# A change to a kernel

A Trainium2 kernel in raw Bass. Each change is traced through the code before it is run; then its result is given, and at the end why.

## The inputs

From the reference program:

~~~python
D_MODEL = 1024
BATCH = 1
SEQ = 512
DEPTH = 2
CTX_LEN = 256
GRID_W = 64
N_MOD = 9
D_FF = 2816
POOL_WINDOWS = (2, 4, 8, 16)
POOL_GROUP = 64
POOL_WIDTH = POOL_GROUP * len(POOL_WINDOWS)
MLA_HEADS = 4
MLA_NOPE = 64
MLA_ROPE = 32
MLA_V = 64
MLA_Q_RANK = 384
MLA_KV_RANK = 256
MLA_WIDTH = MLA_HEADS * MLA_V
DIFF_HEADS = 4
DIFF_DIM = 64
DIFF_V = 2 * DIFF_DIM
DIFF_WIDTH = DIFF_HEADS * DIFF_V
MIX_WIDTH = POOL_WIDTH + MLA_WIDTH + DIFF_WIDTH
IN_POOL = POOL_WIDTH
IN_MLA = MLA_Q_RANK + MLA_KV_RANK + MLA_ROPE
IN_DIFF = 3 * DIFF_HEADS * 2 * DIFF_DIM
IN_WIDTH = IN_POOL + IN_MLA + IN_DIFF
ROPE_BASE = 10000.0
Q_BLOCK = 128
EPS = 1e-6
kernel_name = "hymba_pool_mla_diff_macaron"
F32 = jnp.float32
_drawn_inputs = setup_inputs
def setup_inputs(seed: int = 0) -> dict:
    key = jax.random.key(seed)
    ks = iter(jax.random.split(key, 32))
    def nrm(shape, scale):
        return jax.random.normal(next(ks), shape, F32) * scale
    def gain(shape):
        return 1.0 + nrm(shape, 0.02)
    L = DEPTH
    return {
        "x": nrm((BATCH, SEQ, D_MODEL), 1.0),
        "c": nrm((BATCH, D_MODEL), 1.0),
        "ctx": nrm((BATCH, CTX_LEN, D_MODEL), 1.0),
        "c_ctx": nrm((D_MODEL,), 1.0),
        "w_mod": nrm((L, D_MODEL, N_MOD * D_MODEL), 0.5 * D_MODEL ** -0.5),
        "b_mod": nrm((L, N_MOD * D_MODEL), 0.01),
        "ffn1_norm": gain((L, D_MODEL)),
        "ffn1_w1": nrm((L, D_MODEL, D_FF), D_MODEL ** -0.5),
        "ffn1_w3": nrm((L, D_MODEL, D_FF), D_MODEL ** -0.5),
        "ffn1_w2": nrm((L, D_FF, D_MODEL), D_FF ** -0.5),
        "mix_norm": gain((L, D_MODEL)),
        "w_in": nrm((L, D_MODEL, IN_WIDTH), D_MODEL ** -0.5),
        "w_out": nrm((L, MIX_WIDTH, D_MODEL), MIX_WIDTH ** -0.5),
        "pool_w": nrm((L, len(POOL_WINDOWS), POOL_GROUP, POOL_GROUP), POOL_GROUP ** -0.5),
        "pool_scale": 1.0 + nrm((L, POOL_WIDTH), 0.1),
        "mla_q_norm": gain((L, MLA_Q_RANK)),
        "mla_w_uq": nrm((L, MLA_Q_RANK, MLA_HEADS * (MLA_NOPE + MLA_ROPE)), MLA_Q_RANK ** -0.5),
        "mla_kv_norm": gain((L, MLA_KV_RANK)),
        "mla_w_ukv": nrm((L, MLA_KV_RANK, MLA_HEADS * (MLA_NOPE + MLA_V)), MLA_KV_RANK ** -0.5),
        "diff_lambda": nrm((L, 4, DIFF_DIM), 0.1),
        "diff_subln": gain((L, DIFF_V)),
        "ffn2_norm": gain((L, D_MODEL)),
        "ffn2_w1": nrm((L, D_MODEL, D_FF), D_MODEL ** -0.5),
        "ffn2_w3": nrm((L, D_MODEL, D_FF), D_MODEL ** -0.5),
        "ffn2_w2": nrm((L, D_FF, D_MODEL), D_FF ** -0.5),
        "final_norm": gain((D_MODEL,)),
    }
def setup_inputs(seed=0):
    import zlib
    import numpy as np
    out = dict(_drawn_inputs(seed))
    spreads = {}
    factors = {'b_mod': 3.601,
     'ffn1_norm': 8.0,
     'mix_norm': 8.0,
     'pool_scale': 2.881,
     'mla_q_norm': 8.0,
     'mla_w_uq': 3.284,
     'mla_kv_norm': 8.0,
     'diff_lambda': 8.0,
     'diff_subln': 42.873,
     'ffn2_norm': 8.0,
     'final_norm': 7.956}
    for name, (base, spread) in spreads.items():
        noise = np.random.default_rng([zlib.crc32(name.encode()), seed]).standard_normal(out[name].shape)
        drawn = base * np.exp(spread * noise) if base else spread * noise
        out[name] = __import__('jax').numpy.asarray(drawn.astype(out[name].dtype))
    for name, factor in factors.items():
        out[name] = (out[name] * factor).astype(out[name].dtype)
    return out
~~~

## The kernel

This version passes the check below. Parts that the changes do not touch are left out, as marked.

~~~python
import math
from contextlib import ExitStack
import numpy as np
import concourse.bass as bass
from concourse import mybir
P = 128
D, SEQ, CTX, DEPTH = 1024, 512, 256, 2
TOK = SEQ + CTX
BLK = 512
TAIL = 320
SHIFT_AT = TOK
GRID_W = 64
ROWS = SEQ // GRID_W
N_MOD = 9
D_FF = 2816
KD = D // P
# ... lines 17 to 20 left out
HEADS = 4
# ... lines 22 to 24 left out
DIFF_V = 2 * DDIM
# ... lines 26 to 31 left out
UNITS_MOD = N_MOD * KD
PRO_UNITS = 2 * KD
MOD_T = 2
MOD_W = MOD_T * P
MOD_CUT = 6
# ... lines 37 to 42 left out
T_POOL, T_Q, T_KV, T_KR, T_DQ, T_DK, T_DV, T_IN = 0, 2, 5, 7, 8, 12, 16, 20
M_POOL, M_MLA, M_DIFF = 0, 2, 4
SC_MLA = (NOPE + ROPE) ** -0.5
SC_DIFF = DDIM ** -0.5
LAM_INIT = [0.8 - 0.6 * math.exp(-0.3 * i) for i in range(DEPTH)]
G_FFN1, G_MIX, G_FFN2, G_POOL, G_QN, G_KVN, G_SUB, G_LAYER = 0, 8, 16, 24, 26, 29, 31, 32
G_FINAL = DEPTH * G_LAYER
G_ROWS = G_FINAL + KD
# ... lines 51 to 56 left out
    sweeps, base = [], 0
    def add(layer, what, n, kt, ctx, arg=0):
# ... lines 59 to 90 left out
def ends_step(w):
    return w["what"] == "out" or w["what"].endswith("_down") and w["arg"] == GROUPS - 1
# ... lines 93 to 111 left out
N_PIECES = [len(pieces_of(i)) for i in range(DEPTH)]
# ... lines 113 to 115 left out
def units_before(w, what):
    return sum(v["n"] for v in plan_sweeps() if v["base"] < w["base"] and v["what"].endswith(what))
# ... lines 118 to 123 stand in the diff
N_COUNTS = ROWS + GRID_W + CTX
def build(nc, t, out):
    SWEEPS = plan_sweeps()
    with ExitStack() as stack:
        def sb(name, cols, dt=F32, parts=P):
            return stack.enter_context(nc.sbuf_tensor(name, [parts, cols], dt))
        def sem(name):
            return stack.enter_context(nc.semaphore(name))
        def overlay(*specs):
            with ExitStack() as s:
                return [s.enter_context(nc.sbuf_tensor(n, [P, c], dt)) for n, c, dt in specs]
# ... lines 135 to 138 left out
        ident = sb("ident", P)
        ones = sb("ones", P)
        fold = sb("fold", 32)
        mod = sb("mod", DEPTH * UNITS_MOD * 2)
        b_mod = sb("b_mod", DEPTH * UNITS_MOD)
        gains = sb("gains", G_ROWS)
        silu_c = sb("silu_c", KD * 2)
        scale_a = sb("scale_a", KD * 2)
        bias = [sb(f"bias{i}", 2) for i in range(2)]
# ... lines 148 to 152 left out
        eps_col = sb("eps_col", 1)
# ... lines 154 to 158 left out
        rstd = sb("rstd", TOK)
        buf = [sb(f"buf{i}", TOK) for i in range(4)]
        act_buf, hid_buf, sq = buf[0], buf[1], buf[2:4]
        x_sum = buf[0]
# ... lines 163 to 168 left out
        pool_a, pool_b = overlay(("pool_a", 2 * TOK, F32), ("pool_b", 2 * TOK, F32))
        v_tok = sb("v_tok", (TOK // P) * 512)
        sb("to_line", 160)
        pro_scale, = overlay(("pro_scale", KD * D, F32))
        (_, wq_n, wq_r, _, mla_x, wk_n, wk_v, cos_m, sin_m, _, perm_m) = overlay(
# ... lines 174 to 179 stand in the diff
        x_tok, pro_shift, c_rows, rows, lam_row, silu_wide, scale_row = overlay(
            ("x_tok", (TOK // P) * D, F32), ("pro_shift", KD * D, F32), ("c_rows", P, F32), ("rows", 3 * P, F32),
            ("lam_row", DEPTH * 4 * DDIM, F32), ("silu_wide", KD * 32, F32), ("scale_row", D, F32))
        mod_rows = [x_tok[:, 0:D], scale_row]
        lam_prod = buf[0]
# ... lines 185 to 191 left out
        pair = [stack.enter_context(nc.psum_tensor(f"pair{i}", [P, 1024], F32)) for i in range(4)]
# ... lines 193 to 196 left out
        pair_free = [sem(f"pair_free{s}") for s in range(2)]
        krope_full = sem("krope_full")
        c_full = sem("c_full")
        c_done = sem("c_done")
        small_full = sem("small_full")
# ... lines 202 to 208 left out
        cols_done = sem("cols_done")
        ones_ready = sem("ones_ready")
        cols_out = sem("cols_out")
        lam_out = sem("lam_out")
        wide_zero = sem("wide_zero")
# ... lines 214 to 216 left out
        silu_ready = sem("silu_ready")
# ... lines 218 to 220 left out
        fold_full = sem("fold_full")
# ... lines 222 to 226 left out
        xsq_ready = sem("xsq_ready")
        xsum_ready = sem("xsum_ready")
        xsum_done = sem("xsum_done")
        log_ready = sem("log_ready")
        std_ready = sem("std_ready")
# ... lines 232 to 236 left out
        n_ready = sem("n_ready")
# ... lines 238 to 281 left out
        scaled = sem("scaled")
        turned_diff = sem("turned_diff")
# ... lines 284 to 291 stand in the diff
            L, what = w["layer"], w["what"]
            if what.endswith("_up"):
# ... lines 294 to 310 left out
        def tile(tensor, k, n=TOK, at=0):
            return tensor[:, bass.ds(k * TOK + at, n)]
# ... lines 313 to 333 left out
        def mla_q(h, n, at=0):
            return tile(proj, T_Q + h if h < 3 else T_KR, n, at)[0:NOPE + ROPE, :]
        def mla_k(h, n, at=0):
            return (tile(proj, T_KV + h, n, at) if h < 2 else tile(mla_x, h - 2, n, at))[0:NOPE + ROPE, :]
        def mod_col(L, chunk):
            return (L * UNITS_MOD + chunk * KD) * 2
        def slot(c, s):
            i = 2 * (c % N_SLOT) + s if s < 2 else 2 * N_SLOT + c % N_SLOT
            return slice(i, i + 1)
        def acc_mla(L, c):
# ... lines 344 to 349 stand in the diff
            return tile(proj, T_DQ + h, n, at)
        def o_mla_at(h, at, n=P):
            return tile(proj, T_Q + h // 2 * 2, n, at)
# ... lines 353 to 356 left out
        def _(sp):
            sp.dma_start(c_rows[0:KD, :], as_rows(t["c"][0])).then_inc(c_full, 16)
            sp.dma_start(c_rows[KD:2 * KD, :], as_rows(t["c_ctx"])).then_inc(c_full, 16)
            sp.dma_start(ident[:, :], t["k_ident"]).then_inc(c_full, 16)
            def load_x(a):
                src = t["x"][0][a * P:(a + 1) * P, :] if a < SEQ // P else t["ctx"][0][a * P - SEQ:(a + 1) * P - SEQ, :]
                sp.dma_start(x_tok[:, a * D:(a + 1) * D], src).then_inc(x_full[a], 16)
            def load_first_mod(m, dst):
                wm = t["w_mod"][0].rearrange("(k p) c -> p k c", p=P)
                for k in range(0, KD, KD // 2):
                    sp.dma_start(dst[:, k * D:(k + KD // 2) * D].rearrange("p (k c) -> p k c", c=D),
                                 wm[:, k:k + KD // 2, m * D:(m + 1) * D]).then_inc(pro_full[m][k // (KD // 2)], 16)
            def load_unit(w, i, s, first):
                if not (first and w["base"] == 0):
                    sp.wait_ge(lo_ready[s], w["base"] + i)
# ... lines 372 to 377 left out
                else:
                    sp.dma_start(dst, cols(w, i, s)).then_inc(raw_full[s], 16)
# ... lines 380 to 414 left out
            for q, w in enumerate(SWEEPS):
# ... lines 416 to 445 left out
                if w["what"] == "in" and w["arg"] == 0:
                    sp.dma_start(pool_inv, t["k_pool_inv"]).then_inc(counts_full, 16)
                if w["what"] == "in" and w["arg"] == 6:
                    sp.wait_ge(poolw_zero, w["layer"] + 1)
# ... lines 450 to 453 left out
                if w["what"] == "in" and w["arg"] == T_DV:
# ... lines 455 to 457 left out
                    for s in range(2):
                        sp.wait_ge(unit_done[s], w["base"] + w["n"])
# ... lines 460 to 466 left out
                    for dst, name in ((perm_m, "k_perm_m"), (cos_m, "k_cos_m"), (sin_m, "k_sin_m")):
                        sp.dma_start(dst[:, :], t[name]).then_inc(tabm_full, 16)
                    for k in range(QR // P):
                        sp.dma_start(wq_r[:, k * P:(k + 1) * P].rearrange("p (h c) -> p h c", h=HEADS),
                                     uq[:, k, :, NOPE:NOPE + ROPE]).then_inc(wq_full, 16)
# ... lines 472 to 491 stand in the diff
                if X_PAIR[n] in X_PAIR[:n]:
                    before = X_PAIR.index(X_PAIR[n])
# ... lines 494 to 496 left out
                elif X_PAIR[n] == 3:
                    pe.wait_ge(cols_out, 1)
# ... lines 499 to 504 left out
            def first_mod(m, src):
                pe.wait_ge(silu_ready, 2)
# ... lines 507 to 514 left out
            def mod_columns(m):
                pe.wait_ge(fold_full, 16 * 4)
# ... lines 517 to 522 left out
            def sum_stream(w_cols):
                cnt["x"] += 1
                if cnt["std"]:
                    pe.wait_ge(std_ready, cnt["std"])
                pe.wait_ge(xsum_ready, KD * cnt["x"])
                for a, m in halves(w_cols):
                    pe.matmul(pair[3][:, a:a + m], ones[:, :], x_sum[:, a:a + m], start=True, stop=False)
                pe.wait_ge(xsq_ready, KD * cnt["x"])
                for a, m in halves(w_cols):
                    mm = pe.matmul(pair[3][:, a:a + m], ones[:, :], sq[1][:, a:a + m], start=False, stop=True)
                mm.then_inc(xsum_done, 1)
                cnt["std"] += 1
# ... lines 535 to 542 left out
            def values_mla(L, c):
                h, at, k0, nk = steps_of(L)[c]
# ... lines 545 to 604 left out
            def unit(w, i, s, first):
                open_slot(w, i, s, first)
                for k in range(w["kt"]):
                    if first and s == 0:
                        if w["what"].endswith("_down"):
                            pe.wait_ge(h_ready, cnt["h"] + k + 1)
                        else:
                            norm_row(k)
                    row(w, k, s)
# ... lines 614 to 687 left out
            def last_pair(w):
                ends = (LAST_ROWS[0], LAST_ROWS[-1])
                open_slot(w, w["n"] - 1, 0, False)
                for n in range(KD + LAST_LAG):
# ... lines 692 to 694 left out
                        open_slot(w, w["n"] - 1, 1, False)
                    if n >= LAST_LAG:
# ... lines 697 to 702 stand in the diff
                pe.wait_ge(mod_out, cnt["mod"])
                n = w["n"]
                for j in range(4):
                    mm = pe.matmul(pair[2][32 * j:32 * (j + 1), 0:2 * MOD_T * n], fold[:, :],
# ... lines 707 to 709 left out
            def sweep(w, before):
# ... lines 711 to 716 left out
                else:
                    unit(w, 0, 0, True)
                    if starts_norm(w):
                        sum_stream(norm_width(w))
                    if before is not None and mod_tile(before) is not None:
                        mod_fold(before)
# ... lines 723 to 733 stand in the diff
                    cnt["batch"] += w["n"]
            def mixer(L):
                w_last = [w for w in SWEEPS if w["layer"] == L and w["what"] == "in"][-1]
                more = L < DEPTH - 1
                nq_all = TOK if more else SEQ
# ... lines 739 to 741 left out
                def task_start(a):
# ... lines 743 to 747 left out
                    elif TASKS[a][3] < 2:
                        pe.wait_ge(pair_free[TASKS[a][3]], w_last["base"] + w_last["n"])
# ... lines 750 to 812 left out
                def scores_mla(c):
                    h, at, k0, nk = steps[c]
# ... lines 815 to 830 left out
                def transposes_mla(c):
                    pe.wait_ge(exp_done[2], st0 + c + 1)
                    pe.wait_ge(pt_diff, st0 + c + 1)
                    for a in range(steps[c][3] // P):
                        mm = pe.transpose(pair[3][:, a * P:(a + 1) * P], p_m[:, a * P:(a + 1) * P], ident[:, :])
                    mm.then_inc(t_mla, 1)
                def values_diff(c):
                    h, at, k0, nk = steps[c]
# ... lines 839 to 851 left out
                for c in range(n_steps + 1):
                    if c < n_steps:
                        scores_diff(c)
                    if c:
                        transposes_diff(c - 1)
# ... lines 857 to 870 stand in the diff
                            turn_x(n)
                if w["what"] == "out":
                    mixer(w["layer"])
                sweep(w, SWEEPS[q - 1] if q else None)
                if w["what"] == "in" and w["arg"] == T_DV or w["what"].endswith("_up") and w["arg"] == 1:
# ... lines 876 to 896 stand in the diff
                                  ("diff_subln", G_SUB)):
                    v = as_rows(t[name][L])
                    r0 = L * G_LAYER + col
# ... lines 900 to 913 stand in the diff
                if is_krope(w, s):
                    act.wait_ge(krope_full, 16 * (HEADS - 1) * (w["layer"] + 1))
                if not (first and w["base"] == 0):
                    act.wait_ge(unit_done[s], w["base"] + i)
                act.copy(hi_w[s][:, 0:w["kt"] * P], raw_w[s][:, 0:w["kt"] * P]).then_inc(hi_ready[s], 1)
# ... lines 919 to 929 left out
            def latent_rstd(L):
# ... lines 931 to 937 left out
                act.activation(rs_q[:, 0:m], rs_q[:, 0:m], ACT.Exp, scale=-0.5).then_inc(lat_rstd, 1)
            def square_x(i, s, w_cols):
                act.wait_ge(xsum_ready, KD * cnt["x"] + 2 * i + s)
                act.activation(sq[s][:, 0:w_cols], tile(x, 2 * i + s, w_cols), ACT.Square).then_inc(xsq_ready, 1)
            def std(src, w_cols, n):
# ... lines 943 to 957 left out
            def x_out(n):
                act.wait_ge(xt_done, n + 1)
                act.copy(x_by_token(X_ORDER[n]), turned_x(n)).then_inc(xt_out[0], 1)
# ... lines 961 to 975 left out
            def norm_x(w_cols, w):
                if w is not None:
                    if late_rows(w) and w["base"]:
                        before = [v for v in SWEEPS if v["layer"] == w["layer"] and v["what"] == "out"][0]
                        freed = (KD - 1) * w["layer"]
                        act.wait_ge(row_freed, freed + 3)
                        shift_high(w)
                        for k, rows in enumerate((4, 5, 5, 6)):
                            act.wait_ge(row_freed, freed + rows)
                            high(k, w_cols)
                        split_hi(w, 0, 1, True)
                        act.wait_ge(row_freed, freed + 7)
                        high(4, w_cols)
                        high(5, w_cols)
                        finish(before, before["n"] - 1, 1)
                        act.wait_ge(unit_done[1], before["base"] + before["n"])
                        high(6, w_cols)
                        high(7, w_cols)
                        cnt["n"] += KD
                    elif w["base"] == 0:
                        for k in range(KD):
                            high_half(k, w_cols, 0)
                            if k == 2:
                                split_hi(w, 0, 1, True)
                            if k in (4, 5, 6, 7):
                                square_tok(k - 2)
                        for k in range(KD):
                            high_half(k, w_cols, 1)
                        act.wait_ge(mrow_done, 2)
                        act.copy(mod_rows[0], pair[2][:, :]).then_inc(mrow_out[0], 1)
                        act.wait_ge(mod_out, 2)
                        shift_high(w)
                        cnt["n"] += KD
                    else:
                        split_hi(w, 0, 1, True)
                if w is not None and w["base"] == 0:
                    act.wait_ge(ssq_turned, 1)
                else:
                    cnt["x"] += 1
                    act.wait_ge(xsum_done, cnt["x"])
                std(pair[3], w_cols, D)
                if w is not None and w["base"] == 0:
                    act.wait_ge(lam_ready, 1)
                    act.activation(lam_exp[:, :], lam_sum[:, :], ACT.Exp).then_inc(lam_ready, 1)
            def finish(w, i, s):
                n, what = w["base"] + i + 1, w["what"]
                parts = list(enumerate(halves(width(w, s))))
                if what.endswith("_up"):
                    if s == 0:
                        act.wait_ge(pair_free[0], n)
                        for e, (a, m) in parts:
                            ins = act.activation(act_buf[:, a:a + m], act_buf[:, a:a + m], ACT.Silu,
                                                 bias=bias[0][:, e:e + 1])
                        ins.then_inc(silu_done, 1)
                    else:
                        act.wait_ge(hid_ready, cnt["h"] + i + 1)
                        act.copy(tile(h_hi, i, width(w, 1)), hid_buf[:, 0:width(w, 1)]).then_inc(hhi_ready, 1)
                elif ends_step(w):
                    act.wait_ge(pair_free[s], n)
# ... lines 1035 to 1040 stand in the diff
                    for e, (a, m) in parts:
                        to = tile(proj, w["arg"] + 2 * i + s, m, a)
                        ins = act.activation(to, to, ACT.Identity, bias=bias[s][:, e:e + 1],
                                             scale=SC_DIFF if w["arg"] == T_DQ else 1.0)
                    ins.then_inc(in_done[s], 1)
            def sweep(q):
# ... lines 1047 to 1072 left out
                if ends_step(w) or pairs_up(w) or w["what"] == "in" and w["arg"] >= T_DQ:
                    for i in range(1, w["n"]):
                        between(i)
                elif w["n"] > 1:
                    with act.Fori(1, w["n"]) as i:
# ... lines 1078 to 1083 stand in the diff
                    cnt["n"] += KD
                if w["what"].endswith("_up"):
                    cnt["h"] += FG
            def mixer(L):
                w_last = [w for w in SWEEPS if w["layer"] == L and w["what"] == "in"][-1]
                more = L < DEPTH - 1
# ... lines 1090 to 1092 left out
                for a, (what, arg, who, _) in enumerate(TASKS):
                    if what == "pool":
                        act.wait_ge(task_done, L * len(TASKS) + a + 1)
                        g = L * G_LAYER + G_POOL + arg
                        act.activation(tile(n_hi, M_POOL + arg, nq_all), task_pair(a)[:, 0:nq_all], ACT.Identity,
                                       scale=gains[:, g:g + 1]).then_inc(pool_hi, 1)
# ... lines 1099 to 1131 left out
                def out_diff(c):
                    h, at, k0, nk = steps[c]
# ... lines 1134 to 1136 left out
                    act.activation(squares[:, c % 6 * P:(c % 6 + 1) * P], acc, ACT.Square,
                                   scale=inv_sum[:, slot(c, 0)], accum_out=sub_sum[:, c:c + 1]).then_inc(o_diff, 1)
                def probabilities_mla(c):
                    nk = steps[c][3]
                    act.wait_ge(t_mla, st0 + c + 1)
                    if st0 + c > 1:
                        act.wait_ge(pv_mla, (st0 + c) // 2)
                    act.copy(pt_m[c % 2][:, 0:nk], pair[3][:, 0:nk]).then_inc(pt_mla, 1)
                def turn_inverse(c):
# ... lines 1146 to 1148 left out
                    act.copy(inv_rows, acc_mla(L, c)[:, P:2 * P]).then_inc(inv_turned, 1)
                def high_mla(c):
                    h, at, k0, nk = steps[c]
                    act.wait_ge(o_mla, (st0 + c + 1) // 2)
                    act.copy(tile(n_hi, M_MLA + h // 2, 2 * P, at - P), o_mla_at(h, at - P, 2 * P)).then_inc(mla_hi, 1)
                for c in range(n_steps + 1):
# ... lines 1155 to 1157 left out
                        exponential(c, 0)
                    if c - 3 in pieces:
# ... lines 1160 to 1169 stand in the diff
                        exponential(c, 2)
                    if c % 2:
                        if c >= 3:
                            turn_inverse(c - 2)
                        probabilities_mla(c - 1)
                act.wait_ge(o_diff, st0 + n_steps)
                act.activation(sub_sum[:, 0:n_steps], sub_sum[:, 0:n_steps], ACT.Ln, bias=eps_col[:, 0:1],
                               scale=1.0 / DIFF_V).then_inc(sub_ready, 1)
                act.wait_ge(sub_ready, 2 * L + 1)
                act.activation(sub_sum[:, 0:n_steps], sub_sum[:, 0:n_steps], ACT.Exp, scale=-0.5).then_inc(sub_ready, 1)
                turn_inverse(n_steps - 1)
                high_mla(n_steps - 1)
                for h in range(HEADS):
                    act.wait_ge(turned_diff, L * HEADS + h + 1)
                    act.activation(tile(n_hi, M_DIFF + h, nq_all), pair[3 - h % 2][:, 0:nq_all], ACT.Identity,
                                   scale=sub_gain[:, L:L + 1]).then_inc(mhi_ready, 1)
            for q, w in enumerate(SWEEPS):
                if starts_norm(w):
                    if q == 0:
                        split_hi(w, 0, 0, True)
                        square_tok(0)
                        x_out(1)
                        square_tok(1)
                        x_out(3)
                    norm_x(norm_width(w), w)
# ... lines 1195 to 1204 stand in the diff
            def link(ins):
                nonlocal links
                links += 1
                ins.then_inc(dve_chain, 1)
                dve.wait_ge(dve_chain, links)
# ... lines 1210 to 1220 stand in the diff
                products = lam_prod[:, 512:768].rearrange("p (l d) -> p l d", d=DDIM)
                dve.tensor_tensor(products, lv[:, :, 0, :], lv[:, :, 1, :], ALU.mult).then_inc(cols_out, 1)
                dve.wait_ge(cols_out, 2)
                dve.tensor_reduce(lam_sum[:, :], products, AX.X, ALU.add).then_inc(lam_ready, 1)
            def lam_last():
                dve.wait_ge(lam_ready, 2)
                for L in range(DEPTH):
                    link(dve.tensor_tensor(neg_lam[:, L:L + 1], lam_exp[:, 2 * L + 1:2 * L + 2], lam_exp[:, 2 * L:2 * L + 1],
                                           ALU.subtract))
                    link(dve.tensor_scalar(neg_lam[:, L:L + 1], neg_lam[:, L:L + 1], -LAM_INIT[L], None, ALU.add))
                    g = L * G_LAYER + G_SUB
                    link(dve.tensor_scalar(sub_gain[:, L:L + 1], gains[:, g:g + 1], 1.0 - LAM_INIT[L], None, ALU.mult))
# ... lines 1233 to 1239 left out
            def split_lo(w, i, s):
                dve.wait_ge(hi_ready[s], w["base"] + i + 1)
# ... lines 1242 to 1244 left out
            def clear_x():
                dve.memset(x_sum[:, :], 0.0).then_inc(xsum_ready, 1)
            def add_x(i, s, w_cols):
                dve.wait_ge(xsq_ready, KD * cnt["x"] + 2 * i + s + 1)
                dve.wait_ge(xsum_ready, KD * cnt["x"] + 2 * i + s + 1)
# ... lines 1250 to 1262 left out
            def shift_low(w):
                shift, _ = norm_of(w)
                dve.wait_ge(shift_hi, cnt["scale"])
                dve.tensor_tensor(shift_cols(1), mod[:, shift:shift + 2 * KD].rearrange("p (k e) -> p k e", e=2),
                                  shift_cols(0).bitcast(F32), ALU.subtract).then_inc(shift_ready, 1)
            def low(k, w_cols):
# ... lines 1269 to 1274 left out
                ins.then_inc(n_ready, 1)
            def x_out(n):
                dve.wait_ge(xt_done, n + 1)
                dve.tensor_copy(x_by_token(X_ORDER[n]), turned_x(n)).then_inc(xt_out[1], 1)
            def low_half(k, w_cols, part):
                dve.wait_ge((half_hi, nhi_ready)[part], k + 1)
                for e, a, m, of in (blocks(w_cols)[0::2], blocks(w_cols)[1:2])[part]:
                    ins = dve.scalar_tensor_tensor(out=n_lo[:, bass.ds(of(k), m)], in0=tile(x, k, m, a),
                                                   scalar=scale_a[:, bass.ds(2 * k + e, 1)],
                                                   in1=n_hi[:, bass.ds(of(k), m)].bitcast(F32),
                                                   op0=ALU.mult, op1=ALU.subtract)
                ins.then_inc((half_ready, n_ready)[part], 1)
            def norm_x(w, w_cols):
# ... lines 1288 to 1294 stand in the diff
                    split_lo(w, 0, 0)
                    for k in range(KD):
# ... lines 1297 to 1314 stand in the diff
                    shift_low(w)
                    for k in range(4):
                        low(k, w_cols)
                split_lo(w, 0, 1)
                if late_rows(w):
                    before = [v for v in SWEEPS if v["layer"] == w["layer"] and v["what"] == "out"][0]
                    low(4, w_cols)
                    finish(before, before["n"] - 1, 1)
                    for k in range(5, KD):
                        low(k, w_cols)
                    cnt["n"] += KD
                    if mod_tile(w) is not None:
                        mod_add(w, 0, 0, KD)
                wait_rstd()
            def finish(w, i, s):
# ... lines 1330 to 1332 left out
                if what.endswith("_up"):
# ... lines 1334 to 1339 left out
                    dve.tensor_reduce(bias[s][:, :], bias_cols, AX.X, ALU.add).then_inc(pair_free[s], 1)
                    if s == 1:
                        dve.wait_ge(pair_free[1], n)
# ... lines 1343 to 1391 left out
            def mod_add(w, i, k0, k1, ahead=0):
                b = cnt["batch"] + i
                if k0 == 0:
                    dve.wait_ge(mod_full, (b + 1) * 16)
                    if not (isinstance(b, int) and b == 0):
                        dve.wait_ge(mod_folded, b)
                for k in range(k0, k1):
                    for e in range(2):
                        acc, part = mod_acc[:, e * MOD_W:(e + 1) * MOD_W], mod_w[:, k * MOD_W:(k + 1) * MOD_W]
                        gain = silu_c[:, 2 * k + e:2 * k + e + 1]
                        if k == 0:
                            ins = dve.tensor_scalar(acc, part, gain, None, ALU.mult)
                        else:
                            dve.wait_ge(mod_sum, 2 * KD * b + 2 * k + e - 1)
                            ins = dve.scalar_tensor_tensor(out=acc, in0=part, scalar=gain, in1=acc,
                                                           op0=ALU.mult, op1=ALU.add)
                        ins.then_inc(mod_sum, 1)
                if k1 < KD:
                    return
                dve.wait_ge(mod_sum, 2 * KD * (b + 1))
                at = i * (8 * MOD_T)
                dve.tensor_reduce(mod_part[(cnt["mod"] + ahead) % 2][:, bass.ds(at, 8 * MOD_T)],
                                  mod_acc[:, :].rearrange("p (j f) -> p j f", f=32), AX.X, ALU.add,
                                  apply_transpose=True).then_inc(mod_folded, 1)
            def mod_evict(w):
# ... lines 1417 to 1421 left out
                bias = b_mod[:, u:u + MOD_T * n].rearrange("p (b m) -> p b m", m=MOD_T)
# ... lines 1423 to 1428 left out
                link(dve.tensor_scalar(gate[:, :], mod[:, c:c + 16], 1.0 if w["what"] == "out" else 0.5, None, ALU.mult))
            def sweep(q):
# ... lines 1431 to 1443 left out
                if ends_step(w):
                    clear_x()
                    if w["to"] is not None:
                        scales(w["to"])
# ... lines 1448 to 1453 stand in the diff
                    split_lo(w, 1, 0)
                    if w["arg"] == T_DK:
# ... lines 1456 to 1525 left out
            def mixer(L):
# ... lines 1527 to 1567 left out
                def scale_mla(c):
                    h, at, k0, nk = steps[c]
                    dve.wait_ge(inv_turned, (st0 + c + 1) // 2)
                    dve.tensor_tensor(o_mla_at(h, at), acc_mla(L, c)[:, 0:P], inv_rows, ALU.mult).then_inc(o_mla, 1)
                def low_mla(c):
                    h, at, k0, nk = steps[c]
# ... lines 1574 to 1597 left out
                def scale_diff(h):
                    mine = [c for c in range(n_steps) if steps[c][0] == h]
                    for c in mine:
                        at = steps[c][1]
# ... lines 1602 to 1605 left out
                for h in range(HEADS + 1):
# ... lines 1607 to 1610 left out
                    else:
                        dve.wait_ge(mhi_ready, L * HEADS + h)
                        dve.scalar_tensor_tensor(out=tile(n_lo, M_DIFF + h - 1, nq_all), in0=pair[2 + h % 2][:, 0:nq_all],
                                                 scalar=sub_gain[:, L:L + 1],
                                                 in1=tile(n_hi, M_DIFF + h - 1, nq_all).bitcast(F32),
                                                 op0=ALU.mult, op1=ALU.subtract).then_inc(mix_ready, 1)
            for q, w in enumerate(SWEEPS):
                L = w["layer"]
                if starts_norm(w):
                    norm_x(w, norm_width(w))
                if w["what"] == "out":
                    mixer(L)
# ... lines 1623 to 1632 stand in the diff
            def link(ins):
                nonlocal links
                links += 1
# ... lines 1636 to 1697 left out
    at = np.arange(SEQ)
# ... lines 1699 to 1722 left out
    arrays.update(k_ident=np.eye(P, dtype=np.float32), k_perm_d=perm_d, k_perm_m=perm_m, k_cos_d=cos_d, k_sin_d=sin_d,
                  k_cos_m=cos_m, k_sin_m=sin_m, k_pool_inv=window_counts())
# ... lines 1725 to 1731 left out
~~~

## The check

Each version is built for the chip and then run in the instruction-level simulator with its race detector on. The run must end, and the outputs must be finite and agree with the reference within bounds. A version can fail by a data race, a semaphore race, a deadlock, NaN or inf, wrong values, a read of memory that it has not written, or a refusal by the build. The simulator fills memory that was never written with NaN and refuses most reads of bytes that still belong to an earlier tile. The race detector takes semaphore waits and drains, with what follows from them, as order. Queue order serves between TensorE's matmuls and transposes, except in the row-tile case below; on another engine it does not order a compute instruction's write after an earlier compute instruction's read, whatever the distance. It also counts as data races, when nothing orders them, two engines on one PSUM bank and 32-partition quadrant, reads included; two matmuls from different row tiles of one tiling mode into one bank and quadrant; and two Pool instructions in which different Q7 cores both read or both write the same 16 partitions, the cores being counted from each operand's start partition. A wait on an engine's compute instruction covers its earlier compute instructions. Most reads of SBUF or PSUM bytes last written under another tensor's name are refused, padding included.

## Change 1, to the kernel above

~~~diff
--- before.py
+++ after.py
@@ -118,6 +118,8 @@
 def mods_before(L):
     first = next(w["base"] for w in plan_sweeps() if w["layer"] == L and w["what"] == "in")
     return 2 + sum(1 for v in plan_sweeps() if v["base"] < first and mod_tile(v) is not None)
+def last_step(w):
+    return ends_step(w) and w["to"] is None
 def late_rows(w):
     return w["base"] == 0 or w["what"] == "ffn2_up"
 N_SMALL = 4 + 7 * DEPTH
@@ -174,6 +176,7 @@
             ("pool_rows_hi", 2 * TOK, F32), ("wq_n", 3 * 256, F32), ("wq_r", 3 * P, F32), ("rest_hi", 3 * P, F32),
             ("mla_x", 2 * TOK, F32), ("wk_n", 512, F32), ("wk_v", 512, F32), ("cos_m", SEQ, F32), ("sin_m", SEQ, F32),
             ("pool_rows_lo", 2 * TOK, F32), ("perm_m", P, F32))
+        x_gained, = overlay(("x_gained", KD * SEQ, F32))
         n_hi = sb("n_hi", N_COLS, F32R)
         n_lo = sb("n_lo", N_COLS, F32R)
         proj, v_mla = overlay(("proj", T_IN * TOK, F32), ("v_mla", (TOK // P) * 256, F32))
@@ -284,8 +287,11 @@
         mhi_ready = sem("mhi_ready")
         mix_ready = sem("mix_ready")
         pool_hi = sem("pool_hi")
+        gained = sem("gained")
+        last_gained = sem("last_gained")
+        fin_sums = sem("fin_sums")
         fin_done = sem("fin_done")
-        fin_out = sem("fin_out")
+        fin_out = [sem("fin_out_act"), sem("fin_out_dve")]
         stored = sem("stored")
         dve_chain = sem("dve_chain")
         def cols(w, i, s):
@@ -344,6 +350,11 @@
             return pair[1][:, TOK:1024] if c < N_STEPS[L] - 1 else pair[2][:, P:3 * P]
         def acc_diff(L, c):
             return pair[0][:, TOK:TOK + P] if c < N_STEPS[L] - 1 else pair[2][:, 0:P]
+        fin_sum, fin_rstd, warm = pair[1][:, 0:8], scale_a[:, 0:8], scale_a[:, 8:9]
+        def fin_pair(a):
+            return pair[(a + 2) % 4]
+        def x_gained_at(k, n=SEQ, at=0):
+            return x_gained[:, k * SEQ + at:k * SEQ + at + n]
         def task_pair(a):
             return pair[TASKS[a][3]]
         def o_diff_at(h, at, n=P):
@@ -472,20 +483,22 @@
                         sp.dma_start(wq_n[:, k * 256:(k + 1) * 256].rearrange("p (h c) -> p h c", h=HEADS),
                                      uq[:, k, :, 0:NOPE]).then_inc(wq_full, 16)
             for a in range(SEQ // P):
-                sp.wait_ge(fin_out, a + 1)
+                for e in range(2):
+                    sp.wait_ge(fin_out[e], a + 1)
                 sp.dma_start(out[0][a * P:(a + 1) * P, :], x_tok[:, a * D:(a + 1) * D]).then_inc(stored, 16)
             sp.wait_ge(stored, 16 * (SEQ // P))
         @block.tensor
         def _(pe):
             pe.wait_ge(c_full, 16 * 3)
             pe.transpose(pair[2][:, 0:2 * KD], c_rows[0:2 * KD, :], ident[0:2 * KD, 0:2 * KD]).then_inc(c_done, 1)
-            pe.wait_ge(small_full, 16 * N_SMALL)
-            pe.wait_ge(ones_ready, 1)
-            for L in range(DEPTH):
-                pe.transpose(pair[3][:, L * P:L * P + UNITS_MOD], rows[0:UNITS_MOD, L * P:(L + 1) * P],
-                             ident[0:UNITS_MOD, 0:UNITS_MOD])
-            pe.transpose(pair[3][:, 2 * P:2 * P + G_ROWS], rows[0:G_ROWS, 2 * P:3 * P], ident[0:G_ROWS, 0:G_ROWS])
-            pe.matmul(pair[3][:, 512:1024], ones[0:1, :], lam_row[0:1, :], start=True, stop=True).then_inc(cols_done, 1)
+            def small_columns():
+                pe.wait_ge(small_full, 16 * N_SMALL)
+                pe.wait_ge(ones_ready, 1)
+                for L in range(DEPTH):
+                    pe.transpose(pair[3][:, L * P:L * P + UNITS_MOD], rows[0:UNITS_MOD, L * P:(L + 1) * P],
+                                 ident[0:UNITS_MOD, 0:UNITS_MOD])
+                pe.transpose(pair[3][:, 2 * P:2 * P + G_ROWS], rows[0:G_ROWS, 2 * P:3 * P], ident[0:G_ROWS, 0:G_ROWS])
+                pe.matmul(pair[3][:, 512:1024], ones[0:1, :], lam_row[0:1, :], start=True, stop=True).then_inc(cols_done, 1)
             def turn_x(n):
                 a = X_ORDER[n]
                 pe.wait_ge(x_full[a], 16)
@@ -697,6 +710,16 @@
                         mm = row(w, LAST_ROWS[n - LAST_LAG], 1, ends=ends)
                         if n < KD + LAST_LAG - 1:
                             mm.then_inc(row_freed, 1)
+            def turn_gained(a, tiles):
+                for k in tiles:
+                    mm = pe.transpose(fin_pair(a)[:, k * P:(k + 1) * P], x_gained_at(k, P, a * P), ident[:, :])
+                return mm
+            def last_units(w):
+                unit(w, w["n"] - 1, 0, False)
+                pe.wait_ge(gained, KD - 2)
+                for a in range(2):
+                    turn_gained(a, range(KD - 2))
+                unit(w, w["n"] - 1, 1, False)
             def mod_fold(w):
                 pe.wait_ge(fold_full, 16 * 4)
                 pe.wait_ge(mod_folded, cnt["batch"])
@@ -723,11 +746,13 @@
                     if w["what"] == "in" and w["arg"] == 12:
                         latent_sums(w["layer"])
                     unit(w, 0, 1, True)
-                looped = w["n"] - (w["what"] == "out")
+                looped = w["n"] - (w["what"] == "out" or last_step(w))
                 if looped > 1:
                     with pe.Fori(1, looped) as i:
                         unit(w, i, 0, False)
                         unit(w, i, 1, False)
+                if last_step(w):
+                    last_units(w)
                 if w["what"] == "out":
                     last_pair(w)
                 if mod_tile(w) is not None:
@@ -857,14 +882,15 @@
                     if c < n_steps:
                         scores_mla(c)
                     if c:
+                        transposes_mla(c - 1)
                         values_diff(c - 1)
-                        transposes_mla(c - 1)
                     if c % 2 and c >= 3:
                         values_mla(L, c - 2)
             for q, w in enumerate(SWEEPS):
                 if starts_norm(w):
                     if q == 0:
                         first_mod(1, pro_scale)
+                        small_columns()
                         turn_x(0)
                         mod_columns(1)
                         for n in range(1, 4):
@@ -876,21 +902,41 @@
                     cnt["n"] += KD
                 if w["what"].endswith("_down"):
                     cnt["h"] += FG
-            sum_stream(SEQ)
-            pe.wait_ge(n_ready, cnt["n"] + KD)
+            pe.wait_ge(gained, KD - 1)
+            for a in range(2):
+                turn_gained(a, (KD - 2,))
+            pe.wait_ge(pair_free[0], SWEEPS[-1]["base"] + SWEEPS[-1]["n"])
+            turn_gained(2, range(KD - 1))
+            cnt["x"] += 1
+            pe.wait_ge(pair_free[1], SWEEPS[-1]["base"] + SWEEPS[-1]["n"])
+            pe.wait_ge(xsum_ready, KD * cnt["x"])
+            pe.wait_ge(xsq_ready, KD * cnt["x"])
             for a in range(SEQ // P):
-                if a < 2:
-                    pe.wait_ge(pair_free[a], SWEEPS[-1]["base"] + SWEEPS[-1]["n"])
-                else:
-                    pe.wait_ge(fin_out, a - 1)
-                for k in range(KD):
-                    mm = pe.transpose(pair[a % 2][:, k * P:(k + 1) * P], tile(x, k, P, a * P), ident[:, :])
-                mm.then_inc(fin_done, 1)
+                for e, part in enumerate((x_sum, sq[1])):
+                    mm = pe.matmul(fin_sum[:, 2 * a:2 * a + 2], part[:, a * P:(a + 1) * P], ones[:, 0:2],
+                                   start=(e == 0), stop=(e == 1))
+            mm.then_inc(fin_sums, 1)
+            pe.wait_ge(last_gained, 1)
+            for a in range(3):
+                turn_gained(a, (KD - 1,)).then_inc(fin_done, 1)
+            pe.wait_ge(log_ready, cnt["std"] + 1)
+            turn_gained(3, range(KD)).then_inc(fin_done, 1)
         @block.scalar
         def _(act):
             def small(dst, src):
                 act.dma_start(dst, src).then_inc(small_full, 16)
+            def silu_columns():
+                act.wait_ge(c_done, 1)
+                for e in range(2):
+                    act.activation(silu_c[:, e:2 * KD:2], pair[2][:, e * KD:(e + 1) * KD], ACT.Silu)
+                    if e == 0:
+                        act.wait_ge(wide_zero, 1)
+                    act.activation(silu_wide[:, e:32 * KD:32], pair[2][:, e * KD:(e + 1) * KD], ACT.Silu).then_inc(silu_ready, 1)
             for L in range(DEPTH):
+                if L:
+                    silu_columns()
+                    for g in range(4):
+                        act.dma_start(fold[32 * g:32 * (g + 1), :], t["k_ident"][0:32, 0:32]).then_inc(fold_full, 16)
                 small(rows[0:UNITS_MOD, L * P:(L + 1) * P], as_rows(t["b_mod"][L]))
                 for name, col in (("ffn1_norm", G_FFN1), ("mix_norm", G_MIX), ("ffn2_norm", G_FFN2),
                                   ("pool_scale", G_POOL), ("mla_q_norm", G_QN), ("mla_kv_norm", G_KVN),
@@ -900,14 +946,6 @@
                     small(rows[r0:r0 + v.shape[0], 2 * P:3 * P], v)
             small(rows[G_FINAL:G_ROWS, 2 * P:3 * P], as_rows(t["final_norm"]))
             small(lam_row[0:1, :], t["diff_lambda"].rearrange("l a d -> (l a d)").rearrange("(o n) -> o n", o=1))
-            for g in range(4):
-                act.dma_start(fold[32 * g:32 * (g + 1), :], t["k_ident"][0:32, 0:32]).then_inc(fold_full, 16)
-            act.wait_ge(c_done, 1)
-            for e in range(2):
-                act.activation(silu_c[:, e:2 * KD:2], pair[2][:, e * KD:(e + 1) * KD], ACT.Silu)
-                if e == 0:
-                    act.wait_ge(wide_zero, 1)
-                act.activation(silu_wide[:, e:32 * KD:32], pair[2][:, e * KD:(e + 1) * KD], ACT.Silu).then_inc(silu_ready, 1)
             cnt = dict(x=0, sq=0, std=0, used=None, n=0, h=0, step=0, s=0, otmp=0, dhi=0)
             def split_hi(w, i, s, first):
                 act.wait_ge(raw_full[s], (w["base"] + i + 1) * 16)
@@ -1035,6 +1073,10 @@
                     if w["to"] is not None and not late_rows(w["to"]):
                         high(2 * i + s, norm_width(w["to"]))
                     square_x(i, s, width(w, s))
+                    if last_step(w) and (i, s) != (w["n"] - 1, 1):
+                        k = 2 * i + s
+                        act.activation(x_gained_at(k), tile(x, k, SEQ), ACT.Identity,
+                                       scale=gains[:, G_FINAL + k:G_FINAL + k + 1]).then_inc(gained, 1)
                 elif what == "in":
                     act.wait_ge(pair_free[s], n)
                     act.wait_ge(std_ready, cnt["std"])
@@ -1078,6 +1120,8 @@
                         between(i)
                 if q + 1 < len(SWEEPS) and w["what"] != "out":
                     split_hi(SWEEPS[q + 1], 0, 0, True)
+                if last_step(w):
+                    act.activation(warm, eps_col[:, :], ACT.Ln)
                 if w["what"] != "out":
                     finish(w, w["n"] - 1, 1)
                 if ends_step(w) and w["to"] is not None and not late_rows(w["to"]):
@@ -1160,10 +1204,10 @@
                         high_mla(c - 3)
                     if c < n_steps:
                         exponential(c, 1)
+                    if c and c % 2 == 0:
+                        probabilities_mla(c - 1)
                     if c:
                         out_diff(c - 1)
-                    if c and c % 2 == 0:
-                        probabilities_mla(c - 1)
                     if c < n_steps:
                         if c:
                             act.wait_ge(t_mla, st0 + c)
@@ -1195,10 +1239,15 @@
                 if w["what"] == "out":
                     mixer(w["layer"])
                 sweep(q)
-            norm_x(SEQ, None)
-            for a in range(0, SEQ // P):
+            act.wait_ge(fin_sums, 1)
+            act.activation(fin_rstd, fin_sum, ACT.Ln, bias=eps_col[:, 0:1], scale=1.0 / D).then_inc(log_ready, 1)
+            act.wait_ge(log_ready, cnt["std"] + 1)
+            act.activation(fin_rstd, fin_rstd, ACT.Exp, scale=-0.5).then_inc(std_ready, 1)
+            act.wait_ge(std_ready, cnt["std"] + 1)
+            for a in range(SEQ // P):
                 act.wait_ge(fin_done, a + 1)
-                act.copy(x_tok[:, a * D:(a + 1) * D], pair[a % 2][:, :]).then_inc(fin_out, 1)
+                act.activation(x_tok[:, a * D:a * D + 512], fin_pair(a)[:, 0:512], ACT.Identity,
+                               scale=fin_rstd[:, 2 * a:2 * a + 1]).then_inc(fin_out[0], 1)
         @block.vector
         def _(dve):
             links = 0
@@ -1210,11 +1259,12 @@
             dve.memset(eps_col[:, :], EPS)
             dve.memset(ones[:, :], 1.0).then_inc(ones_ready, 1)
             dve.memset(silu_wide[:, :], 0.0).then_inc(wide_zero, 1)
-            dve.wait_ge(cols_done, 1)
-            dve.tensor_copy(b_mod[:, 0:UNITS_MOD], pair[3][:, 0:UNITS_MOD])
-            dve.tensor_copy(b_mod[:, UNITS_MOD:], pair[3][:, P:P + UNITS_MOD])
-            dve.tensor_copy(gains[:, :], pair[3][:, 2 * P:2 * P + G_ROWS])
-            dve.tensor_copy(lam_prod[:, 0:512], pair[3][:, 512:1024]).then_inc(cols_out, 1)
+            def small_columns():
+                dve.wait_ge(cols_done, 1)
+                dve.tensor_copy(b_mod[:, 0:UNITS_MOD], pair[3][:, 0:UNITS_MOD])
+                dve.tensor_copy(b_mod[:, UNITS_MOD:], pair[3][:, P:P + UNITS_MOD])
+                dve.tensor_copy(gains[:, :], pair[3][:, 2 * P:2 * P + G_ROWS])
+                dve.tensor_copy(lam_prod[:, 0:512], pair[3][:, 512:1024]).then_inc(cols_out, 1)
             def lam_first():
                 dve.wait_ge(cols_out, 1)
                 lv = lam_prod[:, 0:512].rearrange("p (l two d) -> p l two d", two=2, d=DDIM)
@@ -1288,7 +1338,9 @@
                 if w["base"] == 0:
                     dve.wait_ge(mrow_done, 1)
                     dve.tensor_copy(mod_rows[1][:, :], pair[2][:, :]).then_inc(mrow_out[1], 1)
+                    small_columns()
                     x_out(0)
+                    dve.wait_ge(cols_out, 1)
                     first_columns(1)
                     scales(w)
                     x_out(2)
@@ -1297,18 +1349,17 @@
                         low_half(k, w_cols, 0)
                         if k == 2:
                             split_lo(w, 0, 1)
-                        if k in (3, 5):
-                            x_out((k + 5) // 2)
+                        if k in (5, 7):
+                            x_out((k + 3) // 2)
                     for k in range(KD):
                         low_half(k, w_cols, 1)
                     lam_first()
+                    mod_add(w, 0, 0, MOD_CUT)
                     first_columns(0)
                     cnt["mod"] += 1
                     shift_low(w)
                     cnt["n"] += KD
-                    mod_add(w, 0, 0, KD)
                     wait_rstd()
-                    lam_last()
                     return
                 cnt["x"] += 1
                 if late_rows(w):
@@ -1448,6 +1499,10 @@
                         if not late_rows(w["to"]):
                             shift_low(w["to"])
                 finish(w, 0, 0)
+                if q == 0:
+                    mod_add(w, 0, MOD_CUT, KD)
+                if q == 1:
+                    lam_last()
                 up = w["what"].endswith("_up")
                 if w["what"] == "in" and w["arg"] >= T_DK:
                     L = w["layer"]
@@ -1623,10 +1678,14 @@
                 sweep(q)
                 if w["what"] == "in" and w["arg"] == 8:
                     latent_adds(L)
+            dve.wait_ge(pair_free[1], SWEEPS[-1]["base"] + SWEEPS[-1]["n"])
+            dve.tensor_scalar(x_gained_at(KD - 1), tile(x, KD - 1, SEQ), gains[:, G_FINAL + KD - 1:G_FINAL + KD], None,
+                              ALU.mult).then_inc(last_gained, 1)
             wait_rstd()
-            for k in range(KD):
-                dve.scalar_tensor_tensor(out=tile(x, k, SEQ), in0=tile(x, k, SEQ), scalar=gains[:, G_FINAL + k:G_FINAL + k + 1],
-                                         in1=rstd[:, 0:SEQ], op0=ALU.mult, op1=ALU.mult).then_inc(n_ready, 1)
+            for a in range(SEQ // P):
+                dve.wait_ge(fin_done, a + 1)
+                dve.tensor_scalar(x_tok[:, a * D + 512:(a + 1) * D], fin_pair(a)[:, 512:1024], fin_rstd[:, 2 * a:2 * a + 1],
+                                  None, ALU.mult).then_inc(fin_out[1], 1)
         @block.gpsimd
         def _(pool):
             links = 0
~~~

### Trace

1. The hunks, in order.
   - `last_step(w)`: the final down sweep only.
   - `x_gained` overlay: 8*512 columns, 16 KiB, opened and closed just before `n_hi`.
   - Semaphores `gained`, `last_gained`, `fin_sums`; `fin_out` becomes two.
   - `fin_sum` = `pair[1][:, 0:8]`; `fin_rstd`, `warm` in `scale_a`; `fin_pair(a)` = pairs 2, 3, 0, 1.
   - SP: each store waits for both `fin_out`.
   - PE: `small_columns` moves behind `first_mod(1, ...)`; `last_units` added; `transposes_mla` swaps with `values_diff`; new ending.
   - ACT: `silu_columns` and fold DMAs move between the layers' small loads; gained writes; `warm`; `probabilities_mla` before `out_diff` on even c; new ending.
   - DVE: `small_columns` moves into `norm_x`; `x_out` at k 5 and 7; `mod_add` split at `MOD_CUT`; `lam_last` moves to q 1; new ending.

2. `x_gained` placement. `overlay` closes its own stack, so `n_hi` takes the same start and `x_gained` covers the front of `n_hi`. Who may still use `n_hi`? The last down reads `h_hi`, not `n_hi`. ACT writes tile 0 only after `act.wait_ge(pair_free[s], n)` for the last sweep. That comes from DVE after the last down's first unit on PE, and PE's up matmuls precede it. DVE's `low` reads also precede on DVE. Transposes later read bytes written under the name `x_gained` only. Closed.

3. `gained` count. Units (0,0) to (3,1) without the last give 7. `pe.wait_ge(gained, KD - 2)` wants 6, tiles 0 to 5, the last being (2,1). It stands after unit(3,0). Does finish(2,1) need unit(3,1)? It needs `pair_free[1]` at base+3, from unit(2,1), already issued. `looped` is 3, so Fori runs units 1 and 2, then `last_units` runs 3. `between(i)` is unrolled, so `(i, s) != (w["n"] - 1, 1)` compares integers. The body of `between` is left out; nothing printed makes finish(2,1) wait on unit(3,1).

4. Pairs 2 and 3 during the last sweep. `pair[3]` last held the norm sum that ACT's `std` read; `gained` comes from a later ACT instruction and covers that. `pair[2]` last held a turned diff head read by ACT and DVE; `gained` comes from a later ACT instruction and follows `pair_free` from a later DVE instruction. Tiles 0..5 and then 6 and 7 land in disjoint columns. Each transpose overwrites; a cleared bit in the bank leaves data alone, which the Trainium skill's PSUM page states.

5. The sums. `x_sum` and `sq[1]` hold partial squares, as in `sum_stream`, and the waits `KD * cnt["x"]` are the same. lhsT [128, 128 tokens] with `ones[:, 0:2]` gives [128, 2]. For a = 0 the columns are 0:2, for a = 3 they are 6:8. Four groups share one bank: could a `start` spoil another group? Each group's two matmuls are issued together and finish before the next group's start, so only finished data loses its bits. `pair_free[1]` at the final count precedes. Closed.

6. `fin_rstd`. Ln reads PSUM after `fin_sums`; Exp waits on `log_ready` and the scales wait on `std_ready`. `scale_a` was last read by ffn2_up's norm on ACT and DVE. The writes to `warm` and `fin_rstd` follow ACT's waits on `pair_free`, which go through PE and DVE. exp(-0.5 ln(sum/D + eps)) is the wanted factor, per token and thus per partition. Column 2*a fits.

7. `fin_pair(3)` is `pair[1]`, over `fin_sum`. PE waits `log_ready, cnt["std"] + 1`. ACT counts from std=0 and its own final wait uses the same form. PE's start value and the base-0 branch of its sweep are left out, so it cannot be shown that PE counts the base-0 `std`. If it did, the wait is exactly the final Ln. A PE count one short would also have weakened `pe.wait_ge(std_ready, cnt["std"])` before writes to `pair[3]`. That leaves this as the open point, without a printed contradiction.

8. Ending, tile 7. DVE waits for its own `pair_free[1]`, then writes `x_gained_at(7)`; PE waits `last_gained`. Then a = 0, 1, 2 give `fin_done` 1, 2, 3 and a = 3 gives 4. ACT reads columns 0:512 and DVE 512:1024: two different banks. `x_tok` halves are disjoint. Earlier users of those bytes are all behind `fin_done`, which follows PE's waits on ACT and DVE. DVE takes one PSUM tensor and an SBUF pointer scalar, which is legal. DVE's `wait_rstd()` stands where it stood, one `std_ready` per norm. SP waits for both halves.

9. Start, ACT and PE. ACT's `silu_columns` needs `c_done` and `wide_zero`, neither needing the later small loads. Small DMAs: 8 per layer plus 2 is 18 = `N_SMALL`. `first_mod(1)` waits `silu_ready, 2`, so the reads of `pair[2]` are over. `small_columns` on PE then gives `cols_done`, and DVE reaches its copy after `mrow_done, 1`. Could `turn_x(0)` wait on `cols_out` in a cycle? DVE's copies precede `x_out(0)` and need only `cols_done`, issued before `turn_x(0)`. `first_columns(1)` follows `dve.wait_ge(cols_out, 1)`. `lam_first` still waits on `cols_out`. No cycle.

10. `x_out`: k = 5 gives 4, k = 7 gives 5, the same two as before but later. ACT needs them only for `high_half(k, w_cols, 1)`, after all eight first halves. DVE's `low_half(k, ., 0)` up to 7 waits only on `half_hi`. Part 1 on DVE follows both. No cycle.

11. `mod_add(w, 0, 0, 6)` issues 12 products, `mod_sum` 12; the rest starts at k = 6 with a wait for 2*6+0-1 = 11, then 12, up to 16. `cnt["mod"]` has already been raised when the reduce runs, as before. `silu_c` is ordered by PE's `silu_ready` wait and `mrow_done`. The first batch's DMA issue is left out; nothing printed ties it to `first_columns(0)`. `lam_last` at q 1 waits `lam_ready, 2`, which ACT gives in the first norm; `neg_lam` is needed only in the mixer.

12. Mixer, c = 4. PE: `transposes_mla(3)` waits `exp_done[2]` and `pt_diff` at st0+4, the latter releasing `pair[3]` from the diff transposes; neither needs `values_diff(3)`. ACT: `probabilities_mla(3)` needs that transpose and `pv_mla` at st0/2+1 (st0 taken as even), from values_mla(1) at c = 3, which needs `pt_mla` of step 1 from ACT at c = 2. `out_diff(3)` then waits on `values_diff(3)`, next on PE. At odd c the probabilities stay last, after the `t_mla` wait. At c = n_steps the order is the same. No cycle and no bank newly shared: `pair[3]` against `pair[0]` or `pair[2]`.

13. Weighing. No printed line contradicts the order or values. The riskiest access is PE's overwrite of `fin_sum` by `turn_gained(3, ...)`, closed by `pe.wait_ge(log_ready, cnt["std"] + 1)` if PE's count includes the first norm; otherwise it would be a race. The forecast is a pass.

Verdict before the run: it passes the check (chance of passing: 81 in 100).

### Result

The version passed the check. It also gave the right result on a Trainium2 chip.

## Why change 1 passed

A near version failed with a data race:

~~~text
RaceCondition: Single-core race (core 0)
WRITE(fold) without proper synchronization with prior op WRITE(fold) that updates fold_full to 16, but this WRITE only waited on fold_full >= 0. Both are SDMA packets (numbered per (queue, engine) ring, over the whole run, in the order their producers registered them): prior is packets on HWDGE queue of Activation (qActDynamicHW) engines 0,1,2,3,4,5,6,7,8,9,10,11,12,13,14,15 (#0 on engine 0); current is packets on HWDGE queue of Activation (qActDynamicHW) engines 0,1,2,3,4,5,6,7,8,9,10,11,12,13,14,15 (#12 on engine 0): same ring (engine 0), but no packet from #0 up to (not including) #12 carri [cut]
[cut]
~~~

From that version to this one:

~~~diff
--- before.py
+++ after.py
@@ -936,6 +936,6 @@
                 if L:
                     silu_columns()
-                for g in range(4):
-                    act.dma_start(fold[32 * g:32 * (g + 1), :], t["k_ident"][0:32, 0:32]).then_inc(fold_full, 16)
+                    for g in range(4):
+                        act.dma_start(fold[32 * g:32 * (g + 1), :], t["k_ident"][0:32, 0:32]).then_inc(fold_full, 16)
                 small(rows[0:UNITS_MOD, L * P:(L + 1) * P], as_rows(t["b_mod"][L]))
                 for name, col in (("ffn1_norm", G_FFN1), ("mix_norm", G_MIX), ("ffn2_norm", G_FFN2),
~~~

The change moves the `fold` loads into the loop over layers, so they must run on one trip only. The passing text puts `for g in range(4):` under `if L:`, and `range(DEPTH)` with `DEPTH = 2` enters that once, at L = 1. Four DMAs write four different 32-partition bands and add 4 * 16 = 64 to `fold_full`, exactly the `pe.wait_ge(fold_full, 16 * 4)` of `mod_columns` and `mod_fold`.

The near version had the same loop outside the `if`. Its L = 0 trip issued four fold DMAs, then eight small ones, and its L = 1 trip wrote the same bands again. Counting from 0, the thirteenth DMA is #12, which matches the message's pair: prior `WRITE(fold)` #0, current #12, both on the Activation queue, with `fold_full >= 0` waited. The later DMA waited for no completion of the earlier one.

The rule comes from the message and the Trainium skill's DMA page: two DMAs on one queue are not ordered in their writes, and a completion semaphore orders them. In the near version 128 increments would also have let the wait of 64 pass with DMAs still in flight. Both trips copy the same identity bytes, so harm on a chip is doubtful; the near version on a chip is not run.

The trace in hindsight. The forecast was right. Steps 3 to 9 and 12 carried it, following the new ending, the start-up order and the mixer swap. Step 1 saw the fold DMAs move, but step 9 counted only the 18 small DMAs and never the fold ones: four on the L = 1 trip, 64 in all against a wait of 64. The place where the near version broke was thus not closed. Step 7 left PE's `cnt["std"]` open, since that branch is left out; the pass settles that doubt for the simulator. Steps 3, 8 and 12 also leaned on left-out bodies: `between`, `wait_rstd` and the head of `out_diff`.

To carry over. When DMA loads are moved into a loop, count how often each destination is written and compare the total increments with the wait: a second DMA to the same bytes must be ordered behind the first one's completion, even on the same queue.
